# A change to a kernel

A Trainium2 kernel in Tile for eight cores. Each change is traced through the code before it is run; then its result is given, and at the end why.

## The inputs

From the reference program:

~~~python
D_MODEL = 1024
BATCH = 1
SEQ = 512
DEPTH = 1
HEAD_DIM = 64
DIFF_HEADS = 4
DIFF_QK = 2 * HEAD_DIM
DIFF_V = 2 * HEAD_DIM
DIFF_WIDTH = DIFF_HEADS * DIFF_V
SWA_Q_HEADS = 8
SWA_KV_HEADS = 2
SWA_GROUP = SWA_Q_HEADS // SWA_KV_HEADS
SWA_WIDTH = SWA_Q_HEADS * HEAD_DIM
WINDOW = 128
BLOCK = 128
MIX_WIDTH = DIFF_WIDTH + SWA_WIDTH
N_ATT_HEADS = SWA_Q_HEADS + DIFF_HEADS
COL_DQ = DIFF_HEADS * DIFF_QK
COL_DK = DIFF_HEADS * DIFF_QK
COL_DV = DIFF_HEADS * DIFF_V
COL_SQ = SWA_Q_HEADS * HEAD_DIM
COL_SK = SWA_KV_HEADS * HEAD_DIM
COL_SV = SWA_KV_HEADS * HEAD_DIM
IN_WIDTH = COL_DQ + COL_DK + COL_DV + COL_SQ + COL_SK + COL_SV
SPLITS = (COL_DQ, COL_DQ + COL_DK, COL_DQ + COL_DK + COL_DV, COL_DQ + COL_DK + COL_DV + COL_SQ, COL_DQ + COL_DK + COL_DV + COL_SQ + COL_SK)
PEER_HEADS = 8
N_KEYS = 128
N_EXPERTS = N_KEYS * N_KEYS
PEER_QUERY = 256
PEER_HALF = PEER_QUERY // 2
PEER_TOPK = 16
PEER_CHUNK = 128
LN_EPS = 1e-5
DEEPNORM_ALPHA = (2 * DEPTH) ** 0.25
def setup_float32(seed: int = 0) -> dict:
    key = jax.random.key(0)
    ks = jax.random.split(key, 20)
    f32 = jnp.float32
    def nrm(k, shape, s):
        return jax.random.normal(k, shape, f32) * s
    col = jnp.arange(IN_WIDTH)
    is_v = ((col >= SPLITS[1]) & (col < SPLITS[2])) | (col >= SPLITS[4])
    col_scale = jnp.where(is_v, DEEPNORM_BETA, 1.0).astype(f32)
    L, D = DEPTH, D_MODEL
    return {
        "x": nrm(ks[0], (BATCH, SEQ, D), 1.0),
        "c": nrm(ks[1], (BATCH, D), 1.0),
        "w_ada": nrm(ks[2], (L, D, 6 * D), D ** -0.5),
        "b_ada": nrm(ks[3], (L, 6 * D), 0.01),
        "w_in": nrm(ks[4], (L, D, IN_WIDTH), D ** -0.5) * col_scale,
        "lambda_q1": nrm(ks[5], (L, HEAD_DIM), 0.1),
        "lambda_k1": nrm(ks[6], (L, HEAD_DIM), 0.1),
        "lambda_q2": nrm(ks[7], (L, HEAD_DIM), 0.1),
        "lambda_k2": nrm(ks[8], (L, HEAD_DIM), 0.1),
        "subln_g": 1.0 + nrm(ks[9], (L, DIFF_V), 0.02),
        "sinks": nrm(ks[10], (L, SWA_Q_HEADS), 0.5),
        "w_out": nrm(ks[11], (L, MIX_WIDTH, D), MIX_WIDTH ** -0.5 * DEEPNORM_BETA),
        "ln1_g": 1.0 + nrm(ks[12], (L, D), 0.02),
        "ln1_b": nrm(ks[13], (L, D), 0.02),
        "w_pq": nrm(ks[14], (L, D, PEER_HEADS * PEER_QUERY), D ** -0.5),
        "sub_keys": nrm(ks[15], (L, PEER_HEADS, 2, N_KEYS, PEER_HALF), PEER_HALF ** -0.5),
        "u_tab": nrm(ks[16], (L, N_EXPERTS, D), D ** -0.5 * DEEPNORM_BETA),
        "v_tab": nrm(ks[17], (L, N_EXPERTS, D), DEEPNORM_BETA),
        "ln2_g": 1.0 + nrm(ks[18], (L, D), 0.02),
        "ln2_b": nrm(ks[19], (L, D), 0.02),
    }
def setup_float32(seed=0):
    import zlib
    import numpy as np
    out = dict(_drawn_inputs(seed))
    spreads = {}
    factors = {'b_ada': 4.283,
     'lambda_q1': 8.0,
     'lambda_k1': 3.389,
     'lambda_q2': 4.881,
     'lambda_k2': 6.329,
     'subln_g': 7.271,
     'sinks': 5.878,
     'ln2_g': 2.909,
     'ln2_b': 2.842}
    for name, (base, spread) in spreads.items():
        noise = np.random.default_rng([zlib.crc32(name.encode()), seed]).standard_normal(out[name].shape)
        drawn = base * np.exp(spread * noise) if base else spread * noise
        out[name] = __import__('jax').numpy.asarray(drawn.astype(out[name].dtype))
    for name, factor in factors.items():
        out[name] = (out[name] * factor).astype(out[name].dtype)
    return out
def setup_inputs():
    return {k: jnp.asarray(v).astype(jnp.bfloat16) for k, v in setup_float32(0).items()}
~~~

## The kernel

This version passes the check below. Parts that the changes do not touch are left out, as marked.

~~~python
import numpy as np
import concourse.bass as bass
from concourse import mybir
F32 = mybir.dt.float32
BF16 = mybir.dt.bfloat16
I32 = mybir.dt.int32
AF = mybir.ActivationFunctionType
ALU = mybir.AluOpType
AX = mybir.AxisListType
ALL = [list(range(8))]
ALPHA = 2.0 ** 0.25
EPS = 1e-5
LAMBDA_INIT = 0.2
NEG = -1e30
Q = 4
# ... lines 16 to 23 left out
class Plan:
    def __init__(self):
        self.ops = {}
        self.free = {"a": [0.0] * 4, "b": [0.0] * 4}
        self.eng = {}
        self.done = {}
        self.where = {}
        self.table = None
    def op(self, key, eng, fn=None, need=(), dur=0.1, at=0.0, take=None, give=None, prio=None, table=None):
        assert key not in self.ops, key
        if not isinstance(eng, dict):
            eng = {eng: dur}
        self.ops[key] = dict(key=key, eng=eng, fn=fn, need=list(need), at=at, take=take or {}, give=give or {}, prio=prio, table=table)
    def _rank(self):
# ... lines 38 to 43 left out
        def visit(k):
            if k not in rank:
                o = self.ops[k]
                rank[k] = min(o["eng"].values()) + 0.15 + max((visit(u) for u in users[k]), default=0.0)
            return rank[k]
        for k in list(self.ops):
            visit(k)
        for k, o in self.ops.items():
            o["rank"] = rank[k] + (o["prio"] or 0.0)
    def _start(self, o, e):
        t = max(o["at"], self.eng.get(e, 0.0) if e != "X" else 0.0)
        for n in o["need"]:
            t = max(t, self.done[n] + (0.08 if self.where[n] == e else 0.16))
        for tag, c in o["take"].items():
            if len(self.free[tag]) < c:
                return None
# ... lines 60 to 66 stand in the diff
            for k, o in left.items():
                if any(n not in self.done for n in o["need"]):
                    continue
                for e, d in o["eng"].items():
                    t = self._start(o, e)
                    if t is not None:
                        if o["table"] and o["table"] != self.table and e == "A":
                            d += 1.3
                        best.append((t, e, d, o))
            assert best, ("stuck", list(left))
            if until and all(k in optional for k in left) and min(b[0] for b in best) > self.done[until]:
                break
            clear = [b for b in best if b[3]["key"] not in guard["fill"] or not any(
                k in left and b[0] - 0.3 < t < b[0] + b[2] - 0.1 for k, (t, e) in guard["times"].items() if e == b[1])]
            best = clear or best
            t0 = min(b[0] for b in best)
            near = [b for b in best if b[0] <= t0 + 0.25]
            t, e, d, o = max(near, key=lambda b: (b[3]["rank"], -(b[0] + b[2])))
            k = o["key"]
            del left[k]
            end = t + d
            if e != "X":
                self.eng[e] = end
            if o["table"] and e == "A":
                self.table = o["table"]
            for tag, c in o["take"].items():
                self.free[tag] = sorted(self.free[tag])[c:]
            for tag, c in o["give"].items():
                self.free[tag] += [end + 0.1] * c
            self.done[k], self.where[k] = end, e
# ... lines 97 to 110 stand in the diff
    V, A, P, T, S = nc.vector, nc.scalar, nc.gpsimd, nc.tensor, nc.sync
    x, c, w_ada, b_ada, w_in = (ins[k] for k in ("x", "c", "w_ada", "b_ada", "w_in"))
    pid = S.partition_id()
# ... lines 114 to 116 left out
    def bc(ap, axis, n):
        a = ap.unsqueeze(axis)
        shape = list(a.shape)
        shape[axis] = n
        return a.to_broadcast(shape)
    def dep(inst, on, why):
        tc.add_manual_dep(inst.ins, on.ins.name, mybir.DependencyInfo(mybir.DependencyClass.Sync, mybir.DependencyReason.DATA), reason=why)
    def copy(e, out, in_):
        {"V": V.tensor_copy, "A": A.copy, "P": P.tensor_copy}[e](out, in_)
# ... lines 126 to 131 left out
    ):
# ... lines 133 to 136 left out
        G = {}
        def ps(shape, dt=F32, tag="a"):
            return psum.tile(shape, dt, tag=tag, name="ps_" + tag)
        def ps2(shape, dt=F32):
            return ps(shape, dt, tag="b")
# ... lines 142 to 153 left out
        hg = keep.tile([128, 2, 8, 4, 64], BF16, name="hg")
# ... lines 155 to 160 left out
        rowsc = early.tile([4, 128], BF16, name="rowsc")
        x_sb = early.tile([128, 4, 1024], BF16, name="x_sb")
# ... lines 163 to 165 left out
        slp = early.tile([128, 2], F32, name="slp")
        snk16 = keep.tile([128, 1], BF16, name="snk16")
        lqk = early.tile([128, 4, 64], BF16, name="lqk")
        rows = early.tile([33, 128], BF16, name="rows")
        wa2 = early.tile([128, 8, 512], BF16, name="wa2")
# ... lines 171 to 173 left out
        wo = early.tile([128, 8, 1024], BF16, name="wo")
        u_nat = [tables.tile([128, 1024], BF16, name="table", tag="table") for _ in range(16)]
        def wcol(off, n):
            return w_in[0, :, bass.ds(off, n)].rearrange("(k p) n -> p k n", p=128)
        half = pid // 2
        quar = pid // 4
        A.preload_act_table_set("natural_log_exp_and_others")
        A.dma_start(out=x_sb[:, 0:2, :], in_=x[0, 0:256, :].rearrange("(t p) d -> p t d", p=128))
        S.dma_start(out=c_sb[:], in_=c[0, :].rearrange("(p k) -> p k", k=8))
        S.dma_start(out=wa1[:], in_=w_ada[0, :, bass.ds(pid * 256, 256)].rearrange("(p k) n -> p k n", k=8))
        S.dma_start(out=rowsb[:], in_=b_ada[0, bass.ds(pid * 256, 256)].rearrange("(a b) -> a b", b=128))
        S.dma_start(out=wq[:, :, 0:64], in_=wcol(pid * 64, 64))
# ... lines 186 to 220 stand in the diff
        onesm = keep.tile([128, 128], BF16, name="onesm")
        V.memset(onesm[:], 1.0 / 1024)
        onesb = keep.tile([128, 128], BF16, name="onesb")
        V.memset(onesb[:], 1.0)
        epst = keep.tile([128, 1], F32, name="epst")
        V.memset(epst[:], EPS)
        dist = early.tile([128, 512], F32, name="dist")
        P.iota(dist[:], pattern=[[-1, 512]], base=384, channel_multiplier=1, allow_small_or_imprecise_dtypes=True)
        sel = keep.tile([128, 16], BF16, name="sel")
        V.tensor_reduce(out=sel[:], in_=ident[:].rearrange("p (r s) -> p s r", s=16), axis=AX.X, op=ALU.add)
        biasD = early.tile([128, 512], F32, name="biasD")
        biasS = early.tile([128, 256], F32, name="biasS")
        code = keep.tile([128, 2, 128], I32, name="code")
        slot = keep.tile([128, 100], I32, name="slot")
# ... lines 235 to 246 left out
        pl = Plan()
# ... lines 248 to 253 left out
        sc1p = keep.tile([128, 8], F32, name="sc1p")
        m1 = every1[:].rearrange("p r f -> p (r f)")
        m2 = every2[:].rearrange("p r f -> p (r f)")
        def xtr(h, g):
            G["xt", h, g] = tp = ps2([128, 1024], BF16)
            for t in range(2):
                for k in range(4):
                    T.transpose(tp[:, k * 256 + t * 128:k * 256 + (t + 1) * 128], x_sb[:, 2 * h + t, (4 * g + k) * 128:(4 * g + k + 1) * 128], ident[:])
        def xev(h, g, e):
            copy(e, xT[:, 4 * g:4 * g + 4, 256 * h:256 * h + 256], G["xt", h, g][:].rearrange("p (k t) -> p k t", k=4))
        def warm(n):
            junk = ps([128, 512])
            for j in range(n):
# ... lines 267 to 273 stand in the diff
            for f in range(nf):
                for k in range(8):
                    T.matmul(mp[:, f:f + 1], w[:, k, f * 128:(f + 1) * 128], cs[:, k:k + 1], start=(k == 0), stop=(k == 7))
        def mod_send(nf, boff, nm, every):
            mine = keep.tile([128, nf], F32, name="modm" + nm)
            m = V.tensor_tensor(mine[:], G["mv" + nm][:, 0:nf], prmb[:, boff:boff + nf], op=ALU.add)
            if nm == "1":
                dep(x_late, m, "let the modulation pass first")
            G["mine" + nm] = mine
        def brow():
            G["rp"] = rp = ps2([128, 1024], BF16)
            T.transpose(rp[:, 0:2], rowsb[:], ident[0:2, 0:2])
        op("rp", "T", brow, at=14.6, dur=0.1, take={"b": 1}, prio=20, need=["mv1"])
        op("prmb", "V", lambda: V.tensor_copy(prmb[:, 0:2], G["rp"][:, 0:2]), need=["rp"], dur=0.07, give={"b": 1})
# ... lines 288 to 301 stand in the diff
        op("bSs", "P", bias_s, need=["bS"], dur=0.7)
        op("wvd", "P", lambda: P.tensor_copy(wv[:, :, 192:256], wv[:, :, 128:192]), at=21.4, dur=0.55, prio=10)
        op("iotaJ", "P", lambda: P.iota(iotaJ[:], pattern=[[1, 128], [0, 16]], base=0, channel_multiplier=0, allow_small_or_imprecise_dtypes=True), dur=2.4, at=26.0)
        q1 = early.tile([128, 512], BF16, name="q1")
        k1 = early.tile([128, 512], BF16, name="k1")
        vv = early.tile([128, 4, 256], BF16, name="vv")
        def hmod(e, k, h):
            c0 = slice(256 * h, 256 * h + 256)
            if e == "V":
                V.tensor_scalar(hT[:, k, c0], xT[:, k, c0], sc1p[:, k:k + 1], m1[:, k:k + 1], op0=ALU.mult, op1=ALU.add)
            else:
                A.activation(hT[:, k, c0], xT[:, k, c0], AF.Identity, scale=sc1p[:, k:k + 1], bias=m1[:, k:k + 1])
        def qk(k, h):
            c0 = slice(256 * h, 256 * h + 256)
            if k == 0:
                G["qp", h], G["kp", h] = ps([128, 256]), ps([128, 256])
            T.matmul(G["qp", h][:], wq[:, k, :], hT[:, k, c0], start=(k == 0), stop=(k == 7))
# ... lines 319 to 328 stand in the diff
                T.matmul(vp[:], hT[:, k, t * 128:(t + 1) * 128], wv[:, k, :], start=(k == 0), stop=(k == 7))
        for t in range(4):
            op(f"vp{t}", "T", lambda t=t: vproj(t), need=["wvd", f"qk{t // 2}7"], dur=1.0, take={"a": 1}, prio=-3)
            op(f"ve{t}", {"V": 0.34, "A": 0.28}, lambda e, t=t: copy(e, vv[:, t, :], G["vp", t][:]), need=[f"vp{t}"], give={"a": 1}, prio=-3)
        items = [(0, 1), (1, 1), (0, 0), (1, 0), (0, 3), (1, 3), (0, 2), (1, 2)]
        att = early.tile([128, 8, 2, 64], BF16, name="att")
        stat = keep.tile([128, 8, 4], F32, name="stat")
        it = []
        for n, (kind, b) in enumerate(items):
            if kind == 0:
                k0, kw, bias = 0, 128 * (b + 1), biasD[:, 384 - 128 * b:512]
            elif b == 0:
                k0, kw, bias = 0, 128, biasS[:, 128:256]
            else:
                k0, kw, bias = 128 * (b - 1), 256, biasS[:, :]
# ... lines 344 to 348 left out
                op(f"smx{n}", "V", lambda sm=sm, kw=kw: V.tensor_copy(sm[:, kw:kw + 1], snk[:, 1:2]), need=["snk"], dur=0.07)
        def smm(d):
            r = slice(64 * d["kind"], 64 * d["kind"] + 64)
            d["sp"] = ps([128, 512])
# ... lines 353 to 373 left out
        for n, d in enumerate(it):
# ... lines 375 to 382 left out
            op(f"pv{n}", "T", lambda d=d: pv(d), need=[f"cp{n}"] + [f"ve{t}" for t in kbs] + ([f"pv{n - 1}"] if kind else []), dur=0.02 + kw / 128 * 0.08, take=None if kind else {"b": 1})
            if kind:
                op(f"oe{b}", {"V": 0.34, "A": 0.28}, lambda e, b=b: copy(e, att[:, 2 * b:2 * b + 2, :, :], G["o", b][:].rearrange("p (k s t) -> p s k t", k=2, s=2)), need=[f"pv{n}"], give={"b": 1})
        op("gatt", "P", lambda: gather("att", atr_f, att[:].rearrange("p s k t -> p s (k t)"), "R p S f -> S p R f", "rearrange"), need=[f"oe{b}" for b in range(4)])
        op("Xatt", "X", need=["gatt"], dur=2.2)
        prm = keep.tile([128, 33], F32, name="prm")
        lam = keep.tile([128, 4], F32, name="lam")
        lpr = early.tile([128, 2, 64], F32, name="lpr")
        sgl = keep.tile([128, 1], F32, name="sgl")
        aG = keep.tile([128, 16], F32, name="aG")
        nlam = lam[:, 3:4]
# ... lines 394 to 400 stand in the diff
        def rows_t():
            G["rows"] = rp = ps2([128, 1024], BF16)
            T.transpose(rp[:, 0:33], rows[:], ident[0:33, 0:33])
            T.transpose(rp[:, 64:68], rowsc[:], ident[0:4, 0:4])
# ... lines 405 to 411 stand in the diff
            V.tensor_reduce(out=lam[:, 0:2], in_=lpr[:], axis=AX.X, op=ALU.add)
        def lam_c():
            V.tensor_tensor(lam[:, 2:3], lam[:, 1:2], lam[:, 0:1], op=ALU.subtract)
# ... lines 415 to 421 stand in the diff
            V.tensor_scalar(sc2p[:], m2[:, 16:24], 1.0, None, op0=ALU.add)
            V.tensor_tensor(G2[:], sc2p[:], prm[:, 0:8], op=ALU.mult)
            V.tensor_tensor(B2[:], sc2p[:], prm[:, 8:16], op=ALU.mult)
            V.tensor_tensor(B2[:], B2[:], m2[:, 8:16], op=ALU.add)
# ... lines 426 to 429 left out
        wkf = keep.tile([128, 8, 256], BF16, name="wkf")
        uT = keep.tile([128, 8, 2048], BF16, name="uT")
        def xo_t():
            G["xo"] = tp = ps2([128, 1024], BF16)
# ... lines 434 to 437 left out
        def wp_t(p):
            G["wp", p] = tp = ps2([128, 1024], BF16)
            for k in range(8):
                T.transpose(tp[:, k * 128:(k + 1) * 128], wpq[:, k, p * 128:(p + 1) * 128], ident[:])
        def sk_t():
            G["sk"] = tp = ps2([128, 1024], BF16)
# ... lines 444 to 450 left out
                    T.matmul(wp[:, (j * 2 + p) * 128:(j * 2 + p + 1) * 128], wpT[:, p, k * 128:(k + 1) * 128], skT[:, p, :], start=True, stop=True)
        def utr(il):
            G["u", il] = tp = ps2([128, 1024], BF16)
# ... lines 454 to 462 stand in the diff
            op(f"fe{k2}", {"V": 0.6, "A": 0.48}, lambda e, k2=k2: copy(e, wkf[:, 2 * k2:2 * k2 + 2, :], G["f", k2][:].rearrange("p (j n) -> p j n", j=2)), need=[f"fo{k2}"], give={"a": 1}, prio=-9)
        for il in range(16):
            op(f"ut{il}", "T", lambda il=il: utr(il), at=at_u[il], dur=0.5, take={"b": 1}, prio=-10)
            op(f"ue{il}", {"V": 0.6, "A": 0.9}, lambda e, il=il: copy(e, uT[:, :, il * 128:(il + 1) * 128], G["u", il][:].rearrange("p (k e) -> p k e", k=8)), need=[f"ut{il}"], give={"b": 1}, prio=-10)
# ... lines 467 to 523 left out
        def rsq(mr):
            A.activation(mr[:, 1, :], mr[:, 2, :], AF.Ln)
            A.activation(mr[:, 1, :], mr[:, 1, :], AF.Exp, scale=-0.5)
# ... lines 527 to 540 left out
        def ln_e():
            for k in (4, 5):
                V.tensor_scalar(h2[:, k, :], z[:, k, :], G2[:, k:k + 1], B2[:, k:k + 1], op0=ALU.mult, op1=ALU.add)
        def x1_all():
            P.tensor_tensor(z[:, lo], z[:, lo], bc(G["mr"][:, 1, :], 1, 4), op=ALU.mult)
            for k in range(8):
                P.tensor_scalar(x1[:, k, :], z[:, k, :], aG[:, k:k + 1], aG[:, 8 + k:9 + k], op0=ALU.mult, op1=ALU.add)
        op("mom", "V", mom1, need=["st1"], dur=0.75, give={"a": 1}, prio=8)
        op("rsq", "A", lambda: rsq(G["mr"]), need=["mom"], dur=0.5, prio=8)
        op("lnA", "V", ln_a, need=["mom", "gb"], dur=0.8, prio=8)
        op("lnB", "V", ln_b, need=["lnA", "rsq"], dur=0.8, prio=8)
        op("gh0", "P", lambda: gather("h0", hg_f[0], h2[:, lo].rearrange("p k t -> p (k t)"), "R p f -> S p R f"), need=["lnB"], prio=8)
        op("lnC", "V", ln_c, need=["lnB"], dur=0.8, prio=8)
        op("lnD", "A", ln_d, need=["lnC"], dur=0.7, prio=8)
# ... lines 555 to 560 stand in the diff
                G["d", il] = ps([128, 512])
            for k in (k for g in gs_ for k in range(4 * g, 4 * g + 4)):
                T.matmul(G["d", il][:].rearrange("p (r t) -> p r t", r=8), uT[:, k, il * 128:(il + 1) * 128], hg[:, k // 4, :, k % 4, :], start=(k == 0), stop=(k == 7))
        op("Xh0", "X", need=["gh0"], dur=2.8)
        EARLY = 2
        for il in range(EARLY):
            op(f"dl{il}", "T", lambda il=il: dense(il, (0,)), need=["Xh0", f"ue{il}"], dur=1.05, take={"a": 1}, prio=-5)
        tabs = [f"u{s}{il}" for s in "te" for il in range(16)] + [f"dl{il}" for il in range(EARLY)]
        pl.run(until="Xh", optional=tabs, fill=tabs + ["wpt0", "wpt1", "wpe0", "wpe1", "skt", "ske", "iotaJ"] + [f"f{s}{k}" for s in "oe" for k in range(4)])
# ... lines 570 to 575 stand in the diff
        work_cm = tc.sbuf_pool(name="work", bufs=2, reuse_waits="tile")
        work = work_cm.__enter__()
        man_cm = tc.manual_schedule()
        man_cm.__enter__()
# ... lines 580 to 584 left out
        orecv = [late.tile([128, 1024], BF16, name="orecv%d" % q) for q in range(Q)]
        hq = [work.tile([128, 8, 8, 16], BF16, name="hq") for q in range(Q)]
        parts = {0: [(0, 512), (512, 1024)], 1: [(0, 512), (512, 1024)], 2: [(0, 512), (512, 1024)], 3: [(0, 512), (512, 768), (768, 1024)]}
        sends = {q: [(0, 1024)] if q < 3 else parts[3] for q in range(Q)}
# ... lines 589 to 602 stand in the diff
            return t
        def topk_a(q):
            emb = wtile(q, "emb", [128, 2, 128], I32)
            V.scalar_tensor_tensor(emb[:].rearrange("p a b -> p (a b)"), G["sc", q][:, 0:256].bitcast(I32), -128, code[:].rearrange("p a b -> p (a b)"), op0=ALU.bitwise_and, op1=ALU.bitwise_or)
        def topk_b(q):
            embf = R[q]["emb"][:].bitcast(F32)
# ... lines 609 to 617 left out
            V.tensor_tensor(cand[:, 0:64].rearrange("p (a b) -> p a b", a=4), bc(v16[:, 0, 0:4], 2, 16), bc(v16[:, 1, :], 1, 4), op=ALU.add)
            V.tensor_tensor(cand[:, 64:100].rearrange("p (a b) -> p a b", a=12), bc(v16[:, 0, 4:16], 2, 3), bc(v16[:, 1, 0:3], 1, 12), op=ALU.add)
# ... lines 620 to 625 left out
            cef = ce[:].bitcast(F32)
            t16 = wtile(q, "t16", [128, 16], F32)
            crest = wtile(q, "crest", [128, 100], F32)
# ... lines 629 to 639 stand in the diff
            V.tensor_scalar(ab[:, 0, :], t16[:].bitcast(I32), 4, 15, op0=ALU.logical_shift_right, op1=ALU.bitwise_and)
            V.tensor_scalar(ab[:, 1, :], t16[:].bitcast(I32), 15, None, op0=ALU.bitwise_and)
            abf = wtile(q, "abf", [128, 2, 16], BF16)
            V.tensor_copy(abf[:], ab[:])
            eq = wtile(q, "eq", [128, 2, 16, 16], BF16)
            V.tensor_tensor(eq[:], bc(abf[:], 2, 16), iotaA[:], op=ALU.is_equal)
            V.tensor_tensor(eq[:], eq[:], bc(iif[:], 3, 16), op=ALU.mult)
# ... lines 647 to 653 stand in the diff
            G["ix", q] = tp = ps2([128, 1024], BF16)
            for n in range(3):
                T.transpose(tp[0:16, n * 128:(n + 1) * 128], R[q]["ijg"][:, n, :], ident[:])
        def idx_e(e, q):
            isend = wtile(q, "isend", [16, 8, 48], BF16)
            copy(e, isend[:].rearrange("k r (n s) -> k n r s", n=3), G["ix", q][0:16, 0:384].rearrange("k (n r s) -> k n r s", n=3, r=8))
# ... lines 660 to 683 left out
        def load_v():
            vl = []
            for k in range(16):
                v_nat.append(tables.tile([128, 1024], BF16, name="table", tag="table"))
# ... lines 688 to 718 left out
        def f1s(q, a, b):
            a, b = a // 128, b // 128
            A.activation(R[q]["zz2"][:, a:b, 1, :], R[q]["z2"][:, a:b], AF.Square)
# ... lines 722 to 733 left out
            V.tensor_tensor(z2[:], z2[:], bc(R[q]["mr2"][:, 0, :], 1, 8), op=ALU.subtract)
            V.tensor_tensor(z2[:], z2[:], bc(prm[:, 16:24], 2, 16), op=ALU.mult)
        def f2b(q):
            z2 = R[q]["z2"]
            zo = wtile(q, "zo", [128, 8, 16], BF16)
            V.tensor_tensor(z2[:], z2[:], bc(R[q]["mr2"][:, 1, :], 1, 8), op=ALU.mult)
            V.tensor_tensor(zo[:], z2[:], bc(prm[:, 24:32], 2, 16), op=ALU.add)
        def f3(q, g):
            G["f3", q, g] = tp = ps2([128, 1024], BF16)
            for k in range(*((0, 3), (3, 8))[g]):
                T.transpose(tp[0:16, k * 128:(k + 1) * 128], R[q]["zo"][:, k, :], ident[:])
        def f3e(q, g):
            if "osend" not in R[q]:
                wtile(q, "osend", [16, 1024], BF16)
            a, b = ((0, 384), (384, 1024))[g]
            (V.tensor_copy if g else A.copy)(R[q]["osend"][:, a:b], G["f3", q, g][0:16, a:b])
# ... lines 750 to 764 stand in the diff
            op(f"Xi{q}", "X", need=[f"gi{q}"], dur=2.3)
            op(f"oa{q}", "V", lambda q=q: onehot_a(q), need=[f"Xi{q}", "iotaJ"], dur=1.15, prio=40)
            op(f"ob{q}", "V", lambda q=q: onehot_b(q), need=[f"Xi{q}", "iotaJ"], dur=1.15, prio=40)
            op(f"oc{q}", "V", lambda q=q: onehot_c(q), need=[f"ob{q}"], dur=1.2, prio=40)
            for s4 in range(4):
                op(f"wm{q}{s4}", "T", lambda q=q, s4=s4: w_mm(q, s4), need=[f"oa{q}", f"oc{q}"], dur=0.28, take={"b": 1}, prio=50)
                op(f"we{q}{s4}", {"A": 0.48, "V": 0.61}, lambda e, q=q, s4=s4: w_ev(e, q, s4), need=[f"wm{q}{s4}"], give={"b": 1}, prio=50)
            op(f"gw{q}", "P", lambda q=q: gather(f"w{q}", wr_f[q], R[q]["wsend"][:].rearrange("p (c i) s -> p c (i s)", c=8), "R p S f -> S p R f", "rearrange"), need=[f"we{q}{s}" for s in range(4)])
            op(f"Xw{q}", "X", need=[f"gw{q}"], dur=3.2)
            for a, b in groups.get(q, [(0, 4), (4, 8), (8, 12), (12, 16)]):
# ... lines 775 to 781 stand in the diff
            gq = groups.get(q, [(0, 4), (4, 8), (8, 12), (12, 16)])
            runs = [[(n, gr) for n in range(2)] for gr in gq] if q < 3 else [[(n, gr)] for n in range(3) for gr in gq]
            last = {}
            first = set()
            for j, run in enumerate(runs):
                key = f"vm{q}_{j}"
                a, b = run[0][1]
                cols = sum(parts[q][n][1] - parts[q][n][0] for n, _ in run)
                new = [n for n, _ in run if n not in first]
                first.update(new)
                op(key, "T", lambda q=q, run=run: [vmm(q, n, [i]) for i in range(*run[0][1]) for n, _ in run], need=[f"mk{q}_{a}", "vload"] + ([prev] if prev else []),
                   dur=(b - a) * cols / 1024 * 0.52, take={"a": len(new)} if new else None)
                prev = key
                for n, _ in run:
                    last[n] = key
            for n in range(len(parts[q])):
                op(f"ve{q}_{n}", {"V": 0.1 + 0.00098 * (parts[q][n][1] - parts[q][n][0]), "A": 0.05 + 0.00083 * (parts[q][n][1] - parts[q][n][0])}, lambda e, q=q, n=n: v_ev(e, q, n), need=[last[n]], give={"a": 1}, prio=30)
            for a, b in sends[q]:
                op(f"gv{q}_{a}", "P", lambda q=q, a=a, b=b: gather(f"v{q}_{a}", vrecv[q][:, a:b], R[q]["vsend"][:, a:b], "R (S s) f -> S (R s) f", "rearrange"),
                   need=[f"ve{q}_{n}" for n, (c0, c1) in enumerate(parts[q]) if c0 >= a and c1 <= b])
# ... lines 802 to 812 stand in the diff
                op(f"f3{q}{g}", "T", lambda q=q, g=g: f3(q, g), need=[f"fb{q}"], dur=0.27, take={"b": 1}, prio=200)
                op(f"fe{q}{g}", "V" if g else "A", lambda q=q, g=g: f3e(q, g), need=[f"f3{q}{g}"], dur=0.45, give={"b": 1}, prio=40)
            op(f"go{q}", "P", lambda q=q: gather(f"o{q}", orecv[q][:], R[q]["osend"][:], "R s f -> S (R s) f"), need=[f"fe{q}{g}" for g in range(2)])
            op(f"Xo{q}", "X", need=[f"go{q}"], dur=2.6)
            op(f"so{q}", "S", lambda q=q: store(q), need=[f"Xo{q}"], dur=0.6)
        pl.run()
# ... lines 819 to 822 left out
~~~

## The check

Each version is built for the chip and then run in the instruction-level simulator with its race detector on. The run must end, and the outputs must be finite and agree with the reference within bounds. A version can fail by a data race, a semaphore race, a deadlock, NaN or inf, wrong values, a read of memory that it has not written, or a refusal by the build. The simulator fills memory that was never written with NaN and refuses most reads of bytes that still belong to an earlier tile. Tile gives a tile its slot at its first write; tiles of one tag take their slots in the order in which the code first writes them, while other ready work may be reordered; a deadlock over slots is found when the kernel is built.

## Change 1, to the kernel above

~~~diff
--- before.py
+++ after.py
@@ -60,7 +60,7 @@
             t = max(t, sorted(self.free[tag])[c - 1])
         return t
     def _go(self, left, until, optional, skip, guard, emit):
-        left = {k: o for k, o in left.items() if k not in skip}
+        left = {k: o for k, o in left.items() if k not in skip and not any(n in skip and n not in self.done for n in o["need"])}
         times = {}
         while left:
             best = []
@@ -97,14 +97,19 @@
             times[k] = (t, e)
             if emit and o["fn"]:
                 o["fn"](e) if len(o["eng"]) > 1 else o["fn"]()
+            if emit and guard["fill"] and k not in guard["fill"] and abs(t - guard["times"].get(k, (t, e))[0]) > 0.15:
+                guard["times"] = self._chain(left, guard["fill"])
         return left, times
+    def _chain(self, ops, fill):
+        keep = ({t: list(f) for t, f in self.free.items()}, dict(self.eng), dict(self.done), dict(self.where), self.table)
+        times = self._go(ops, None, (), fill, {"fill": (), "times": {}}, False)[1]
+        self.free, self.eng, self.done, self.where, self.table = keep
+        return times
     def run(self, until=None, optional=(), fill=()):
         self._rank()
         guard = {"fill": (), "times": {}}
         if fill:
-            keep = ({t: list(f) for t, f in self.free.items()}, dict(self.eng), dict(self.done), dict(self.where), self.table)
-            guard = {"fill": set(fill), "times": self._go(self.ops, None, (), set(fill), guard, False)[1]}
-            self.free, self.eng, self.done, self.where, self.table = keep
+            guard = {"fill": set(fill), "times": self._chain(self.ops, set(fill))}
         self.ops = self._go(self.ops, until, optional, (), guard, True)[0]
 def kernel(tc, ins, outs):
     nc = tc.nc
@@ -186,35 +191,35 @@
         S.dma_start(out=wk[:, :, 0:64], in_=wcol(pid * 64 + 512, 64))
         S.dma_start(out=wq[:, :, 64:128], in_=wcol(pid * 64 + 1536, 64))
         S.dma_start(out=wk[:, :, 64:128], in_=wcol(quar * 64 + 2048, 64))
-        x_late = S.dma_start(out=x_sb[:, 2:4, :], in_=x[0, 256:512, :].rearrange("(t p) d -> p t d", p=128))
         S.dma_start(out=slp[:], in_=slopes_d[bass.ds(pid, 1), :].to_broadcast([128, 2]))
         S.dma_start(out=snk16[:], in_=ins["sinks"][0:1, bass.ds(pid, 1)].to_broadcast([128, 1]))
+        S.dma_start(out=rowsc[:], in_=b_ada[0, bass.ds(pid * 512 + 2048, 512)].rearrange("(a b) -> a b", b=128))
+        for i, k in enumerate(("ln1_g", "ln1_b", "ln2_g", "ln2_b")):
+            S.dma_start(out=rows[i * 8:(i + 1) * 8, :], in_=ins[k][0, :].rearrange("(a b) -> a b", b=128))
+        S.dma_start(out=rows[32:33, :], in_=ins["subln_g"][:, :])
+        x_late = S.dma_start(out=x_sb[:, 2:4, :], in_=x[0, 256:512, :].rearrange("(t p) d -> p t d", p=128))
         bulk = [S.dma_start(out=wv[:, :, 0:128], in_=wcol(half * 128 + 1024, 128)),
                 S.dma_start(out=wv[:, :, 128:192], in_=wcol(quar * 64 + 2176, 64))]
-        S.dma_start(out=rowsc[:], in_=b_ada[0, bass.ds(pid * 512 + 2048, 512)].rearrange("(a b) -> a b", b=128))
+        for i, k in enumerate(("lambda_q1", "lambda_q2", "lambda_k1", "lambda_k2")):
+            S.dma_start(out=lqk[:, i, :], in_=ins[k][0:1, :].to_broadcast([128, 64]))
         wa2v = w_ada[0, :, bass.ds(pid * 512 + 2048, 512)].rearrange("(p k) n -> p k n", k=8)
         for i in range(4):
             bulk.append(S.dma_start(out=wa2[:, 2 * i:2 * i + 2, :], in_=wa2v[:, 2 * i:2 * i + 2, :]))
-        for i, k in enumerate(("ln1_g", "ln1_b", "ln2_g", "ln2_b")):
-            S.dma_start(out=rows[i * 8:(i + 1) * 8, :], in_=ins[k][0, :].rearrange("(a b) -> a b", b=128))
-        S.dma_start(out=rows[32:33, :], in_=ins["subln_g"][:, :])
-        for i, k in enumerate(("lambda_q1", "lambda_q2", "lambda_k1", "lambda_k2")):
-            S.dma_start(out=lqk[:, i, :], in_=ins[k][0:1, :].to_broadcast([128, 64]))
+        def load_u(a, b):
+            for k in range(a, b):
+                bulk.append(S.dma_start(out=u_nat[k][:], in_=ins["u_tab"][0, k * 128:(k + 1) * 128, :]))
+        load_u(0, 2)
         bulk.append(S.dma_start(out=xo[:], in_=x[0, bass.ds(pid * 64, 64), :]))
+        for k in (4, 5, 6, 7, 0, 1, 2, 3):
+            bulk.append(S.dma_start(out=wo[:, k, :], in_=ins["w_out"][0, k * 128:(k + 1) * 128, :]))
         bulk.append(S.dma_start(out=sk[:], in_=ins["sub_keys"][0, 0].rearrange("s n d -> n s d")))
         for i in range(2):
             bulk.append(S.dma_start(out=wpq[:, 4 * i:4 * i + 4, :], in_=ins["w_pq"][0, 512 * i:512 * i + 512].rearrange("(k p) n -> p k n", p=128)))
-        def load_u(a, b):
-            for k in range(a, b):
-                bulk.append(S.dma_start(out=u_nat[k][:], in_=ins["u_tab"][0, k * 128:(k + 1) * 128, :]))
-        load_u(0, 4)
-        for k in (4, 5, 6, 7, 0, 1, 2, 3):
-            bulk.append(S.dma_start(out=wo[:, k, :], in_=ins["w_out"][0, k * 128:(k + 1) * 128, :]))
-        load_u(4, 16)
+        load_u(2, 16)
         for i in range(4, len(bulk)):
             dep(bulk[i], bulk[i - 4], "keep the transfer queue short for the exchanges")
-        at_u = [28.0 + 0.8 * i for i in range(4)] + [37.6 + 0.8 * i for i in range(12)]
-        at_wo = 37.0
+        at_u = [25.9, 26.7] + [36.9 + 0.8 * i for i in range(14)]
+        at_wo = 33.4
         ident = keep.tile([128, 128], BF16, name="ident")
         V.memset(ident[:], 1.0)
         P.affine_select(out=ident[:], in_=ident[:], pattern=[[-1, 128]], compare_op=ALU.is_equal, fill=0.0, base=0, channel_multiplier=1)
@@ -267,7 +272,7 @@
                 T.matmul(junk[:], ident[:], x_sb[:, 0, 0:512], start=True, stop=True)
         for h in range(2):
             for g in range(2):
-                op(f"xt{h}{g}", "T", lambda h=h, g=g: xtr(h, g), dur=0.85, at=12.8 + 6.2 * h, take={"b": 1}, prio=5)
+                op(f"xt{h}{g}", "T", lambda h=h, g=g: xtr(h, g), dur=0.85, at=12.8 + 6.3 * h, take={"b": 1}, prio=5)
                 op(f"xe{h}{g}", {"V": 0.6, "A": 0.9}, lambda e, h=h, g=g: xev(h, g, e), need=[f"xt{h}{g}"], give={"b": 1})
         def matvec(w, nf, nm):
             G["mv" + nm] = mp = ps([128, 512])
@@ -288,14 +293,14 @@
         op("mv1", "T", lambda: matvec(wa1, 2, "1"), at=14.5, dur=0.5, take={"a": 1}, prio=40)
         op("mm1", "V", lambda: mod_send(2, 0, "1", every1), need=["mv1", "prmb"], dur=0.07, give={"a": 1}, prio=20)
         op("g1", "P", lambda: gather("m1", every1[:], G["mine1"][:], "R p f -> S p R f"), need=["mm1"])
-        op("X1", "X", need=["g1"], dur=2.9)
+        op("X1", "X", need=["g1"], dur=1.05)
         op("sc1p", "V", lambda: V.tensor_scalar(sc1p[:], m1[:, 8:16], 1.0, None, op0=ALU.add), need=["X1"], dur=0.07)
         op("warm1", "T", lambda: warm(4), need=["mv1", "rp"], dur=1.5, take={"a": 1}, give={"a": 1})
         snk = keep.tile([128, 2], F32, name="snk")
-        op("snk", "V", lambda: V.tensor_scalar(snk[:, 1:2], snk16[:], -1.0, None, op0=ALU.mult), at=19.5, dur=0.07)
-        op("bD", "V", lambda: V.tensor_scalar(biasD[:], dist[:], slp[:, 0:1], None, op0=ALU.mult), at=19.5, dur=0.4, prio=-8)
+        op("snk", "V", lambda: V.tensor_scalar(snk[:, 1:2], snk16[:], -1.0, None, op0=ALU.mult), at=17.4, dur=0.07)
+        op("bD", "V", lambda: V.tensor_scalar(biasD[:], dist[:], slp[:, 0:1], None, op0=ALU.mult), at=17.4, dur=0.4)
         op("bDs", "P", lambda: P.affine_select(out=biasD[:], in_=biasD[:], pattern=[[-1, 512]], compare_op=ALU.is_ge, fill=NEG, base=384, channel_multiplier=1), need=["bD"], dur=0.56)
-        op("bS", "V", lambda: V.tensor_scalar(biasS[:], dist[:, 256:512], slp[:, 1:2], None, op0=ALU.mult), at=19.5, dur=0.26, prio=-8)
+        op("bS", "V", lambda: V.tensor_scalar(biasS[:], dist[:, 256:512], slp[:, 1:2], None, op0=ALU.mult), at=17.4, dur=0.26)
         def bias_s():
             P.affine_select(out=biasS[:], in_=biasS[:], pattern=[[-1, 256]], compare_op=ALU.is_ge, fill=NEG, base=128, channel_multiplier=1)
             P.affine_select(out=biasS[:], in_=biasS[:], pattern=[[1, 256]], compare_op=ALU.is_ge, fill=NEG, base=-1, channel_multiplier=-1)
@@ -319,10 +324,10 @@
             T.matmul(G["kp", h][:], wk[:, k, :], hT[:, k, c0], start=(k == 0), stop=(k == 7))
         for h in range(2):
             for k in range(8):
-                op(f"h{h}{k}", {"V": 0.2, "A": 0.42}, lambda e, k=k, h=h: hmod(e, k, h), need=["sc1p", f"xe{h}{k // 4}"])
-                op(f"qk{h}{k}", "T", lambda k=k, h=h: qk(k, h), need=[f"h{h}{k}"] + ([f"qk{h}{k - 1}"] if k else []), dur=0.24, at=17.0, take={"a": 2} if k == 0 else None, prio=10)
-            op(f"q1{h}", "A", lambda h=h: A.activation(q1[:, 256 * h:256 * h + 256], G["qp", h][:], AF.Copy, scale=0.125), need=[f"qk{h}7"], dur=0.27, give={"a": 1})
-            op(f"k1{h}", "V", lambda h=h: V.tensor_copy(k1[:, 256 * h:256 * h + 256], G["kp", h][:]), need=[f"qk{h}7"], dur=0.34, give={"a": 1})
+                op(f"h{h}{k}", {"V": 0.2, "A": 0.42}, lambda e, k=k, h=h: hmod(e, k, h), need=["sc1p", f"xe{h}{k // 4}"], prio=10 - 10 * h)
+                op(f"qk{h}{k}", "T", lambda k=k, h=h: qk(k, h), need=[f"h{h}{k}"] + ([f"qk{h}{k - 1}"] if k else []), dur=0.24, at=17.0, take={"a": 2} if k == 0 else None, prio=20 - 10 * h)
+            op(f"q1{h}", "A", lambda h=h: A.activation(q1[:, 256 * h:256 * h + 256], G["qp", h][:], AF.Copy, scale=0.125), need=[f"qk{h}7"], dur=0.27, give={"a": 1}, prio=10)
+            op(f"k1{h}", "V", lambda h=h: V.tensor_copy(k1[:, 256 * h:256 * h + 256], G["kp", h][:]), need=[f"qk{h}7"], dur=0.34, give={"a": 1}, prio=10)
         def vproj(t):
             G["vp", t] = vp = ps([128, 256])
             for k in range(8):
@@ -394,7 +399,7 @@
         sc2p = keep.tile([128, 8], F32, name="sc2p")
         G2 = keep.tile([128, 8], F32, name="G2")
         B2 = keep.tile([128, 8], F32, name="B2")
-        op("mv2", "T", lambda: matvec(wa2, 4, "2"), at=24.5, dur=0.9, take={"a": 1}, prio=-4)
+        op("mv2", "T", lambda: matvec(wa2, 4, "2"), at=25.0, dur=0.9, take={"a": 1}, prio=-4)
         op("mm2", "V", lambda: mod_send(4, 2, "2", every2), need=["mv2", "prm"], dur=0.07, give={"a": 1}, prio=-4)
         op("g2", "P", lambda: gather("m2", every2[:], G["mine2"][:], "R p f -> S p R f"), need=["mm2"])
         op("X2", "X", need=["g2"], dur=3.0)
@@ -405,7 +410,7 @@
         def rows_e():
             V.tensor_copy(prm[:], G["rows"][:, 0:33])
             V.tensor_copy(prmb[:, 2:6], G["rows"][:, 64:68])
-        op("rows", "T", rows_t, at=26.0, dur=0.1, take={"b": 1}, prio=-5)
+        op("rows", "T", rows_t, at=21.0, dur=0.1, take={"b": 1}, prio=-5)
         op("prm", "V", rows_e, need=["rows"], dur=0.2, give={"b": 1}, prio=-5)
         def lam_a():
             V.tensor_tensor(lpr[:], lqk[:, 0:2, :], lqk[:, 2:4, :], op=ALU.mult)
@@ -415,7 +420,7 @@
             V.tensor_scalar(lam[:, 3:4], lam[:, 2:3], LAMBDA_INIT, None, op0=ALU.subtract)
             V.tensor_scalar(sgl[:], prm[:, 32:33], 1.0 - LAMBDA_INIT, None, op0=ALU.mult)
             V.tensor_scalar(aG[:], prm[:, 0:16], ALPHA, None, op0=ALU.mult)
-        op("lamA", "V", lam_a, at=29.0, dur=0.5, prio=-4)
+        op("lamA", "V", lam_a, at=23.5, dur=0.5, prio=-4)
         op("lamB", "A", lambda: A.activation(lam[:, 0:2], lam[:, 0:2], AF.Exp), need=["lamA"], dur=0.1, prio=-4)
         op("lamC", "V", lam_c, need=["lamB", "prm"], dur=0.4, prio=-4)
         def gb():
@@ -454,9 +459,9 @@
             for k in range(8):
                 T.transpose(tp[:, k * 128:(k + 1) * 128], u_nat[il][:, k * 128:(k + 1) * 128], ident[:])
         for p in range(2):
-            op(f"wpt{p}", "T", lambda p=p: wp_t(p), at=28.0, dur=0.5, take={"b": 1}, prio=-9)
+            op(f"wpt{p}", "T", lambda p=p: wp_t(p), at=36.2, dur=0.5, take={"b": 1}, prio=-9)
             op(f"wpe{p}", {"V": 0.6, "A": 0.9}, lambda e, p=p: copy(e, wpT[:, p, :], G["wp", p][:]), need=[f"wpt{p}"], give={"b": 1}, prio=-9)
-        op("skt", "T", sk_t, at=27.0, dur=0.1, take={"b": 1}, prio=-9)
+        op("skt", "T", sk_t, at=34.8, dur=0.1, take={"b": 1}, prio=-9)
         op("ske", {"V": 0.2, "A": 0.26}, lambda e: copy(e, skT[:], G["sk"][:, 0:256].rearrange("p (a b) -> p a b", a=2)), need=["skt"], give={"b": 1}, prio=-9)
         for k2 in range(4):
             op(f"fo{k2}", "T", lambda k2=k2: fold(k2), need=["wpe0", "wpe1", "ske"], dur=0.43, take={"a": 1}, prio=-9)
@@ -555,6 +560,7 @@
         op("lnE", "V", ln_e, need=["lnC"], dur=0.46, prio=8)
         op("gh1", "P", lambda: gather("h1", hg_f[1], h2[:, hi].rearrange("p k t -> p (k t)"), "R p f -> S p R f"), need=["lnD", "lnE", "gh0"], prio=8)
         op("Xh", "X", need=["gh1"], dur=3.3)
+        op("gelus", "A", lambda: A.preload_act_table_set("gelu_and_others"), need=["rsq", "lamB"], dur=1.3)
         op("x1", "P", x1_all, need=["gh1", "lamC"], dur=3.6)
         def dense(il, gs_):
             if ("d", il) not in G:
@@ -570,6 +576,9 @@
         lane["cm"].__exit__(None, None, None)
         man_cm.__exit__(None, None, None)
         early_cm.__exit__(None, None, None)
+        for k, o in pl.ops.items():
+            if k[:2] in ("ut", "ue"):
+                o["prio"] = 3.0
         late_cm = tc.sbuf_pool(name="late", bufs=1, reuse_waits="tile")
         late = late_cm.__enter__()
         ga = late.tile([128, 16, 512], BF16, name="ga")
@@ -589,14 +598,13 @@
         names = [f"i{q}" for q in range(Q)] + [f"w{q}" for q in range(Q)] + [f"v{q}_{a}" for q in range(Q) for a, b in sends[q]] + [f"o{q}" for q in range(Q)]
         bufs = [t[:] for t in irs] + wr_f + [vrecv[q][:, a:b] for q in range(Q) for a, b in sends[q]] + [t[:] for t in orecv]
         open_lanes(names, bufs, "post")
-        def relayout(e, q):
-            for g in range(2):
-                i = (V.tensor_copy if e == "V" else A.copy)(hq[q][:, 4 * g:4 * g + 4], hg[:, g, :, :, q * 16:(q + 1) * 16].rearrange("p r k s -> p k r s"))
-            G["rl", q] = i
-        def score(q):
-            G["sc", q] = sp = ps2([128, 512])
-            for k in range(8):
-                T.matmul(sp[:, 0:256], hq[q][:, k].rearrange("p r s -> p (r s)"), wkf[:, k, :], start=(k == 0), stop=(k == 7))
+        def relayout(e, q, g):
+            G["rl", q] = {"V": V.tensor_copy, "A": A.copy, "P": P.tensor_copy}[e](hq[q][:, 4 * g:4 * g + 4], hg[:, g, :, :, q * 16:(q + 1) * 16].rearrange("p r k s -> p k r s"))
+        def score(q, g):
+            if g == 0:
+                G["sc", q] = ps2([128, 512])
+            for k in range(4 * g, 4 * g + 4):
+                T.matmul(G["sc", q][:, 0:256], hq[q][:, k].rearrange("p r s -> p (r s)"), wkf[:, k, :], start=(k == 0), stop=(k == 7))
         R = [dict() for q in range(Q)]
         def wtile(q, nm, shape, dt):
             R[q][nm] = t = work.tile(shape, dt, name=nm)
@@ -629,11 +637,11 @@
             gs = wtile(q, "gs", [128, 4], F32)
             V.max(out=t16[:, 0:8], in_=cef)
             V.match_replace(out=crest[:], in_to_replace=t16[:, 0:8], in_values=cef, imm_value=-3e38)
-            V.tensor_scalar(gs[:, 0:1], t16[:, 0:1], -1.0, None, op0=ALU.mult)
+            V.tensor_scalar(gs[:, 0:1], t16[:, 0:1], -0.5, None, op0=ALU.mult)
             V.max(out=t16[:, 8:16], in_=crest[:])
         def topk_e(q):
             ge = wtile(q, "ge", [128, 16], F32)
-            A.activation(ge[:], R[q]["t16"][:], AF.Exp, bias=R[q]["gs"][:, 0:1], accum_out=R[q]["gs"][:, 1:2])
+            A.activation(ge[:], R[q]["t16"][:], AF.Tanh, scale=0.5, bias=R[q]["gs"][:, 0:1])
         def topk_c(q):
             t16, iif = R[q]["t16"], R[q]["iif"]
             ab = wtile(q, "ab", [128, 2, 16], I32)
@@ -647,7 +655,11 @@
             ijg = wtile(q, "ijg", [128, 3, 16], BF16)
             V.tensor_reduce(out=ijg[:, 0:2, :], in_=eq[:].rearrange("p s a k -> p s k a"), axis=AX.X, op=ALU.add)
         def topk_d(q):
-            gs = R[q]["gs"]
+            gs, ge = R[q]["gs"], R[q]["ge"]
+            V.tensor_scalar(ge[:], ge[:], -1.0, 1.0, op0=ALU.mult, op1=ALU.add)
+            V.reciprocal(ge[:], ge[:])
+            V.tensor_scalar(ge[:], ge[:], 2.0, -1.0, op0=ALU.mult, op1=ALU.add)
+            V.tensor_reduce(out=gs[:, 1:2], in_=ge[:], axis=AX.X, op=ALU.add)
             V.reciprocal(gs[:, 2:3], gs[:, 1:2])
             V.tensor_scalar(R[q]["ijg"][:, 2, :], R[q]["ge"][:], gs[:, 2:3], None, op0=ALU.mult)
         def idx_t(q):
@@ -750,15 +762,16 @@
         def store(q):
             S.dma_start(out=outs[0][0].rearrange("(r q s) d -> q r s d", r=8, q=Q)[q], in_=orecv[q][:])
         groups = {0: [(0, 4), (4, 8), (8, 12), (12, 14), (14, 15), (15, 16)]}
-        op("vload", "S", load_v, need=["rl0"], dur=14.0)
+        op("vload", "S", load_v, need=["rl01"], dur=14.0)
         for q in range(Q):
-            op(f"rl{q}", {"V": 0.45, "A": 1.05}, lambda e, q=q: relayout(e, q), need=["Xh"], prio=0 if q == 0 else -5)
-            op(f"sc{q}", "T", lambda q=q: score(q), need=[f"rl{q}"] + [f"fe{k}" for k in range(4)], dur=1.05, take={"b": 1}, prio=60 - 10 * q)
-            op(f"ta{q}", "V", lambda q=q: topk_a(q), need=[f"sc{q}"], dur=0.4, give={"b": 1}, prio=40)
+            for g in range(2):
+                op(f"rl{q}{g}", {"V": 0.22, "A": 0.53, "P": 0.75}, lambda e, q=q, g=g: relayout(e, q, g), need=["Xh" if g else "Xh0"], prio=20 if q == 0 else -5)
+                op(f"sc{q}{g}", "T", lambda q=q, g=g: score(q, g), need=[f"rl{q}{g}"] + [f"fe{k}" for k in (range(4) if g == 0 else ())] + ([f"sc{q}0"] if g else []), dur=0.55, take=None if g else {"b": 1}, prio=60 - 10 * q)
+            op(f"ta{q}", "V", lambda q=q: topk_a(q), need=[f"sc{q}1"], dur=0.4, give={"b": 1}, prio=40)
             op(f"tb{q}", "V", lambda q=q: topk_b(q), need=[f"ta{q}"], dur=3.0, prio=40)
-            op(f"te{q}", "A", lambda q=q: topk_e(q), need=[f"tb{q}"], dur=0.3, table="exp")
+            op(f"te{q}", "A", lambda q=q: topk_e(q), need=[f"tb{q}"], dur=0.3, prio=40)
             op(f"tc{q}", "V", lambda q=q: topk_c(q), need=[f"tb{q}"], dur=2.2, prio=40)
-            op(f"td{q}", "V", lambda q=q: topk_d(q), need=[f"tc{q}", f"te{q}"], dur=0.25, prio=40)
+            op(f"td{q}", "V", lambda q=q: topk_d(q), need=[f"tc{q}", f"te{q}"], dur=0.6, prio=40)
             op(f"it{q}", "T", lambda q=q: idx_t(q), need=[f"td{q}"], dur=0.3, take={"b": 1}, prio=50)
             op(f"ie{q}", {"A": 0.37, "V": 0.35}, lambda e, q=q: idx_e(e, q), need=[f"it{q}"], give={"b": 1}, prio=50)
             op(f"gi{q}", "P", lambda q=q: gather(f"i{q}", irs[q][:], R[q]["isend"][:], "R k S f -> S (R k) f", "rearrange"), need=[f"ie{q}"])
@@ -775,7 +788,7 @@
                 op(f"mk{q}_{a}", "V", lambda q=q, a=a, b=b: mask(q, a, b), need=[f"Xw{q}"] + [f"ge{i}" for i in range(a, b)], dur=0.08 + 0.065 * (b - a))
         for il in range(16):
             op(f"d{il}", "T", lambda il=il: dense(il, (1,) if il < EARLY else (0, 1)), need=["Xh", f"ue{il}"] + ([f"dl{il}"] if il < EARLY else []), dur=1.05 if il < EARLY else 2.1, take=None if il < EARLY else {"a": 1}, prio=-0.01 * il)
-            op(f"ge{il}", "A", lambda il=il: A.activation(ga[:, il, :], G["d", il][:], AF.Gelu), need=[f"d{il}"], dur=0.5, give={"a": 1}, table="gelu", prio=20)
+            op(f"ge{il}", "A", lambda il=il: A.activation(ga[:, il, :], G["d", il][:], AF.Gelu), need=[f"d{il}"], dur=0.5, give={"a": 1}, prio=20)
         op("lnexp", "A", lambda: A.preload_act_table_set("natural_log_exp_and_others"), need=[f"ge{i}" for i in range(16)] + [f"te{q}" for q in range(Q)], dur=1.3)
         prev = None
         for q in range(Q):
@@ -802,11 +815,11 @@
                 op(f"Xv{q}_{a}", "X", need=[f"gv{q}_{a}"], dur=2.4)
                 op(f"f1{q}_{a}", "T", lambda q=q, a=a, b=b: f1(q, a, b), need=[f"Xv{q}_{a}"], dur=0.1 + (b - a) / 1024 * 0.15, take={"b": 1}, prio=200)
                 op(f"fz{q}_{a}", "V", lambda q=q, a=a, b=b: f1z(q, a, b), need=[f"f1{q}_{a}", "x1"], dur=0.5, give={"b": 1}, prio=40)
-                op(f"fs{q}_{a}", "A", lambda q=q, a=a, b=b: f1s(q, a, b), need=[f"fz{q}_{a}", "lnexp"], dur=0.2, prio=40)
+                op(f"fs{q}_{a}", "A", lambda q=q, a=a, b=b: f1s(q, a, b), need=[f"fz{q}_{a}"], dur=0.2, prio=40)
                 op(f"fc{q}_{a}", "V", lambda q=q, a=a, b=b: f1c(q, a, b), need=[f"fz{q}_{a}"], dur=0.14, prio=40)
                 op(f"f2{q}_{a}", "T", lambda q=q, a=a, b=b: f2(q, a, b), need=[f"fs{q}_{a}", f"fc{q}_{a}"] + ([f"f2{q}_{pa}" for pa, pb in sends[q] if pb == a]), dur=0.05 + (b - a) / 1024 * 0.15, take=None if a else {"b": 1}, prio=200)
             op(f"fm{q}", "V", lambda q=q: f2m(q), need=[f"f2{q}_{sends[q][-1][0]}"], dur=0.7, give={"b": 1}, prio=40)
-            op(f"fr{q}", "A", lambda q=q: rsq(R[q]["mr2"]), need=[f"fm{q}"], dur=0.4, prio=40)
+            op(f"fr{q}", "A", lambda q=q: rsq(R[q]["mr2"]), need=[f"fm{q}", "lnexp"], dur=0.4, prio=40)
             op(f"fa{q}", "V", lambda q=q: f2a(q), need=[f"fm{q}"], dur=0.5, prio=40)
             op(f"fb{q}", "V", lambda q=q: f2b(q), need=[f"fa{q}", f"fr{q}"], dur=0.5, prio=40)
             for g in range(2):
~~~

### Trace

1. Hunks in order. `_go` filters `left` by unmet skipped needs and re-plans through `_chain`. The load order on `nc.sync` changes: `rowsc`, `rows`, `lqk`, `u_nat`, `wo`, `x_late`. Start times, durations or priorities change for, among others, `xt`, `X1`, `snk`, `bD`, `bS`, `h`, `qk`, `q1`, `k1`, `mv2`, `rows`, `lamA`, `wpt` and `skt`. A `gelus` table preload is added. Priority 3.0 is set for remaining `ut`/`ue`. `relayout` and `score` are split by half `g`, touching `hq` (pool `work`, bufs=2) and one PSUM "b" tile. `topk_b/e/d` replace Exp by Tanh. `vload` needs `rl01`. The `table=` arguments go, and the need on `lnexp` moves from `fs` to `fr`.

2. `_chain`. Does a simulated plan leak state? It copies the `free` lists, `eng`, `done`, `where` and `table`, then restores them, and `_go` deletes only from its own `left`. The filter drops dependents by one level only. The fill list holds `ut/ue`, `dl`, `wpt/wpe`, `skt/ske`, `fo/fe` and `iotaJ`, whose printed dependents in the first run are themselves fill, so nothing else needs dropping. One exposure remains: a re-plan while fill ops hold PSUM slots can meet `assert best`, since `ue` or `fe` is skipped and never gives. The "b" slots would have to run short at that moment, with fill holding some of them; this is possible but not shown.

3. Load order. Can `x_late` block what it waits for? `dep(x_late, m)` waits for `mm1`, which reads `mv1` (`wa1`, `c_sb`) and `prmb` (`rowsb`). Those loads are issued earlier on `nc.sync`. The moved `rowsc` and `rows` loads now stand in front of `x_late`. `bulk[i]` depends on `bulk[i-4]`, always earlier on the same queue. `load_u(0, 2)` then `load_u(2, 16)` writes the `table` tiles in order 0 to 15. No cycle.

4. Moved start times. `rows` at 21.0 and `lamA` at 23.5 are planning numbers. The operands `rows`, `rowsc` and `lqk` are still written by the DMAs named, so Tile makes the readers wait. A wrong estimate costs time only, as long as the order that it gives on each queue can run.

5. Tanh. With y = t16 − max, `gs[:, 0:1]` is −0.5·max and `scale=0.5` gives t = tanh(y/2). Then 1−t lies in [1, 2], its reciprocal in [0.5, 1], and 2/(1−t)−1 = (1+t)/(1−t) = e^y. First element: y=0, t=0, result 1. Far element: t=−1, result 0. The sum in `gs[:, 1:2]`, formerly the accumulator output, is now written by `tensor_reduce` before `V.reciprocal` reads it. `td` needs both `tc` and `te`. The values hold.

6. Tables. `gelus` follows `rsq` and `lamB`; the attention Exps lie upstream of `rsq` by data. `fr` (Ln, Exp) needs `lnexp`, which needs every `ge` and every `te`. `f1s` (Square) may precede it. The Trainium skill says the back end puts a load before every activation that needs one, so a set mismatch would cost time.

7. `score`. `sc{q}0` takes one "b" tile and runs k=0..3 with start at k=0. `sc{q}1` runs k=4..7 and needs `sc{q}0`. `ta{q}` needs `sc{q}1` and gives the slot back. A [128, 512] F32 tile is 2048 bytes, one bank, so no other group shares it. The Trainium skill says that matmuls complete in program order. The split sum is sound.

8. `relayout`. GpSimd is now allowed: `hq` and `hg` are both SBUF tiles of BF16, and shapes are [128, 4, 8, 16] on both sides. Half 0 reads `hg[:, 0]`, the same arrival that `dl0` already reads after `Xh0`. These accesses are legal.

9. Slots of `hq`. Which tile holds each slot? `hq = [work.tile(..., name="hq") for q in range(Q)]` makes four tiles of one tag in a pool with `bufs=2`. Slots come at first write: hq[0] and hq[1] take both. The first write of hq[2], `rl20`, then has to wait until the last reader of hq[0] is done. That reader is now `sc01`, which needs `rl01`, which needs `Xh`. The plan has no `take` for these slots, so it does not know of the wait.

10. Old order by hand. `rl0` to `rl3` all needed `Xh` and each wrote a whole tile. `rl2` could stand ahead of `sc0` in code order, but `sc0` on the tensor engine needed only `rl0`, which was placed first with higher rank. The wait of `rl2` could therefore end with no later relayout.

11. New order by hand. In the second `pl.run()`, `rl00`, `rl10`, `rl20` and `rl30` need only `Xh0`, while `rl01`, `rl11`, `rl21` and `rl31` need `Xh`. `Xh0` is `gh0`+2.8; `Xh` is `gh1`+3.3, and `gh1` needs `lnD` and `lnE` after `gh0`'s input. So half 0 is ready roughly two microseconds or more before half 1. `_go` takes the ops within 0.25 of the earliest start, so rank cannot lift `rl01` over an `rl20` that can start much earlier.

12. Is there a free engine in that gap? GpSimd is taken by `x1` for 3.6 after `gh1`. `ue` prefers Vector (0.6 against 0.9) when both are free, and the remaining `ut` are paced 0.8 apart, so Scalar has planned idle time after `lnD` and `gelus`. For Scalar free at `Xh0`+0.16, `rl00`, `rl10`, `rl20` and `rl30` at 0.53 each occupy about 2.1. Thus `rl20` and likely `rl30` are issued before any half 1. The exact clock depends on left-out lines.

13. The cycle. If `rl01` also goes to the engine holding `rl20`, that queue stops: `rl20` waits for `sc01`, `sc01` for `rl01`, and `rl01` stands behind `rl20`. With `rl01` on another engine, hq[0] is freed, but `rl30` waits for `sc11`, which needs `rl11`; if `rl11` sits behind `rl30`, the same cycle closes. The plan believes both engines free, since it charges no slot wait. The cycle is over pool slots inside `manual_schedule`, so the build would find it.

14. Remaining: does `vload` see a valid `G["rl", 0]`? It needs `rl01`, which sets it. The raised `ut`/`ue` priority keeps take and give pairing, and emission follows the plan.

15. Weighing. Arithmetic, PSUM grouping and load order close. The strongest fault is the half-0 relayout, which claims a third `hq` slot before the readers that release the first can run. It hinges on planned engine choice, so it is probable and not certain. The assert of step 2 ranks below it. The forecast is a deadlock over the `hq` slots.

Verdict before the run: it deadlocks (chance of passing: 36 in 100).

### Result

The version deadlocked.

~~~text
concourse.bass_interp.DeadlockException: Deadlock detected!
Tile hq_950 (needed by I-957, InstTensorCopy from kernel.py::602) is waiting for a slot of tag 'hq' (without tag= or offset=, a tile's tag is its name) of pool 'work' (bufs=2); all of that tag's slots are held by hq_948, hq_949.
If the tiles on a line above must be live at the same time, raise bufs= for their tag or give some of them another tag.
Core 0, ins I-958, InstTensorCopy from kernel.py::602 deadlocked waiting for instruction I-957, InstTensorCopy from kernel.py::602 to start in instruction I-958
Core 0, ins I-964, InstTensorCopy from kernel.py::602 deadlocked waiting for instruction I-958, InstTensorCopy from kernel.py::602 to start in instruction I-964
Core 0, ins I-968, InstMatmult from kernel.py::607 deadlocked waiting for instruction I-964, InstTensorCopy from kernel.py::602 to complete in instruction I-968
Core 0, ins I-969, InstMatmult from kernel.py::607 deadlocked waiting for instruction I-964, InstTensorCopy from kernel.py::602 to complete in instruction I-969
Core 0, ins I-969, InstMatmult from kernel.py::607 deadlocked waiting for instruction I-968, InstMatmult from kernel.py::607 to start in instruction I-969
Core 0, ins I-970, InstMatmult from kernel.py::607 deadlocked waiting for instruction I-969, InstMatmult from kernel.py::607 to start in instruction I-970
Core 0, ins I-971, InstMatmult from kernel.py::607 deadlocked waiting for instruction I-964, InstTensorCopy from 
~~~

## Trying a fix

Steps 9 to 13 found it: hq_950, needed by copy I-957, finds hq_948 and hq_949 holding both slots; I-958 and I-964 queue behind, and matmult I-968 needs I-964. Relayouts of quarter q must follow `sc{q-2}1`, either half first, without more SBUF. The message is cut.

~~~diff
--- before.py
+++ after.py
@@ -766,5 +766,5 @@
         for q in range(Q):
             for g in range(2):
-                op(f"rl{q}{g}", {"V": 0.22, "A": 0.53, "P": 0.75}, lambda e, q=q, g=g: relayout(e, q, g), need=["Xh" if g else "Xh0"], prio=20 if q == 0 else -5)
+                op(f"rl{q}{g}", {"V": 0.22, "A": 0.53, "P": 0.75}, lambda e, q=q, g=g: relayout(e, q, g), need=["Xh" if g else "Xh0"] + ([f"sc{q - 2}1"] if q > 1 else []), prio=20 if q == 0 else -5)
                 op(f"sc{q}{g}", "T", lambda q=q, g=g: score(q, g), need=[f"rl{q}{g}"] + [f"fe{k}" for k in (range(4) if g == 0 else ())] + ([f"sc{q}0"] if g else []), dur=0.55, take=None if g else {"b": 1}, prio=60 - 10 * q)
             op(f"ta{q}", "V", lambda q=q: topk_a(q), need=[f"sc{q}1"], dur=0.4, give={"b": 1}, prio=40)
~~~

Every write of the third and fourth `hq` tile is now emitted after the scores that free a slot, so no relayout of quarters 0 or 1 can stand behind such a wait. The needs point only to earlier quarters and add no space. The reordered plan may expose another `bufs=2` tag, such as `ge` or `t16`, and the cut message may hide a later fault; passing remains more likely than not. Chance of passing: 76 in 100.

The patched version passed the check.

The run bears out that the added need on `sc{q - 2}1`, for quarters 2 and 3, breaks the circle; it was not repeated on a chip. The patch cures the fault and keeps the split. It tells the plan of a wait that the two slots impose anyway: with quarters 0 and 1 in both slots, no half-0 copy of quarter 2 or 3 could run before a score had freed one. "no relayout of quarters 0 or 1 can stand behind such a wait" is too strong: `rl11` may stand behind `rl20`, harmlessly, since `sc01` does not need `rl11`.

## Why change 1 failed

A first write past `bufs` waits for the last reader of an earlier tile, so in a fixed order nothing which that reader depends on may stand behind the write on its queue. The rule applies here because four `hq` tiles share `bufs=2`, and the plan has no `take` for them. After the change `rl20` needs only `Xh0`, while `sc01`, the last reader of the first tile, needs `rl01` and so `Xh`; the plan could therefore place a first write of a third tile ahead of a half-1 copy that its release depends on. Before the change one op wrote the whole tile, so of the relayouts `sc0` needed only `rl0`, and none behind `rl2`; its other needs were `fe0` to `fe3`.

On a chip. The build stops while the instructions are being ordered, so no program exists and nothing reaches a chip.

The trace in hindsight. Steps 9 and 13 decided it. Two steps slip without changing the forecast. Step 10 says that `sc0` needed only `rl0`, but its printed needs also hold `fe0` to `fe3`. Step 2 counts only "b" slots, though the fill ops `fo` and `dl` hold "a" slots, which a re-plan could lack as well.

The gap in step 11 recounts to a little over two microseconds in planned time: 1.5 for `lnC` and `lnD`, 0.5 more for `Xh`, plus hand-offs. Step 12 is the guess: engine idle time rests on left-out lines, as it says. The message settles that the copies chain on one another, likely on one queue, without printing the engine.

The `assert best` doubt of step 2 did not stop this build. The patched version keeps `_chain` and its filter, and it passed.

To carry over. When a hand-made plan fixes the order of ops that write rotating tiles, check that the plan knows the slot wait, above all after such an op is split into parts with different needs: no first write of a tile past `bufs` may be placed, on one engine's queue, ahead of an op that the release it waits for depends on.
